# A change to a kernel

A Trainium2 kernel in raw Bass. Each change is traced through the code before it is run; then its result is given, and at the end why.

## The inputs

From the reference program:

~~~python
D_MODEL = 1024
BATCH = 1
SEQ = 512
DEPTH = 1
HEAD_DIM = 64
A_HEADS = D_MODEL // 128
B_HEADS = D_MODEL // 256
C_HEADS = D_MODEL // 256
A_DIM = A_HEADS * HEAD_DIM
B_DIM = B_HEADS * HEAD_DIM
C_DIM = C_HEADS * HEAD_DIM
D_MIX = A_DIM + B_DIM + C_DIM
IN_SPLITS = (A_DIM, A_DIM, A_DIM, A_HEADS, 2 * B_DIM, B_DIM, B_HEADS, B_HEADS, B_DIM, C_DIM, C_DIM, C_DIM, C_DIM)
IN_WIDTH = 3 * A_DIM + A_HEADS + 4 * B_DIM + 2 * B_HEADS + 4 * C_DIM
Q_BLOCK = 128
MLSTM_CHUNK = 64
HGRN_CHUNK = 16
MLSTM_CONV = 4
FFN_CONV = 3
D_FF = ((8 * D_MODEL // 3 + 255) // 256) * 256
EPS = 1e-6
ROPE_THETA = 10000.0
NORM_EPS = 1e-6
DIFF_HEADS = 4
DIFF_HEAD_DIM = 64
DIFF_V_DIM = 2 * DIFF_HEAD_DIM
DIFF_WIDTH = DIFF_HEADS * DIFF_V_DIM
DIFF_QK_COLS = DIFF_HEADS * 2 * DIFF_HEAD_DIM
MLA_HEADS = 4
MLA_NOPE = 128
MLA_ROPE = 64
MLA_V = 128
MLA_Q_RANK = 384
MLA_KV_RANK = 256
MLA_WIDTH = MLA_HEADS * MLA_V
IN_COLS = sum(SPLIT_SIZES)
_drawn_inputs = setup_inputs
def setup_inputs(seed=0):
    out = dict(first_inputs(seed))
    for name, value in second_inputs(seed + 1).items():
        if name != "x":
            out[name + "_2"] = value
    return out
def setup_inputs(seed=0):
    import zlib
    import numpy as np
    out = dict(_drawn_inputs(seed))
    spreads = {}
    factors = {'a_q_g': 5.184,
     'a_k_g': 5.099,
     'out_g': 4.174,
     'norm_ffn_g': 4.647,
     'ffn_conv_b': 4.396,
     'norm_in_2': 3.403,
     'diff_lambda_q1_2': 43.584,
     'diff_lambda_q2_2': 8.0,
     'diff_lambda_k2_2': 8.0,
     'diff_subln_2': 22.538,
     'mla_q_norm_2': 8.0,
     'mla_kv_norm_2': 8.0,
     'diff_lambda_k1_2': 8.0}
    for name, (base, spread) in spreads.items():
        noise = np.random.default_rng([zlib.crc32(name.encode()), seed]).standard_normal(out[name].shape)
        drawn = base * np.exp(spread * noise) if base else spread * noise
        out[name] = __import__('jax').numpy.asarray(drawn.astype(out[name].dtype))
    for name, factor in factors.items():
        out[name] = (out[name] * factor).astype(out[name].dtype)
    return out
~~~

## The kernel

This version passes the check below. Parts that the changes do not touch are left out, as marked.

~~~python
from contextlib import ExitStack
import numpy as np
import concourse.bass as bass
from concourse import mybir
F32 = mybir.dt.float32
F32R = mybir.dt.float32r
BF16 = mybir.dt.bfloat16
I32 = mybir.dt.int32
ACT = mybir.ActivationFunctionType
ALU = mybir.AluOpType
AX = mybir.AxisListType
P = 128
T = 512
NB = T // P
D = 1024
KD = D // P
HD = 64
AH, BH, CH = 8, 4, 4
LC = 16
NC = T // LC
DFF = 2816
FT = DFF // P
FHALF = (12, FT - 12)
HSLOT = 14
EPS = 1e-6
NEG = -1e30
LAMBDA_INIT = 0.2
MLA_SCALE = 192.0 ** -0.5
SLOT = 2048
KIB = 1024
OFF_AQ, OFF_AK, OFF_AV, OFF_AF, OFF_BQK, OFF_BV, OFF_BI, OFF_BF, OFF_BO, OFF_CQ, OFF_CF, OFF_CI, OFF_CG, _ = (
# ... lines 32 to 34 left out
PCOL = {}
# ... lines 36 to 40 left out
NPC = sum(n for _, n in PCOL.values())
CCOL = {}
# ... lines 43 to 45 left out
NCC = sum(n for _, n in CCOL.values())
def constant_table():
    t = np.zeros((P, NCC), np.float32)
    r, c = np.arange(P)[:, None], np.arange(P)[None, :]
    def put(name, value):
        at, n = CCOL[name]
        t[:value.shape[0], at:at + n] = value
# ... lines 53 to 63 left out
    half = np.arange(0, 64, 2, dtype=np.float32)
    freq = np.float32(10000.0) ** (-half / np.float32(64))
    put("freq", np.tile(freq, 4)[:, None].astype(np.float32))
# ... lines 67 to 69 left out
def two_blocks(nc, x_d, w_in_d, b_in_d, w_gate_d, w_out_d, w_up_d, w_down_d, pos_d, w_in2_d, lam_d, w_uq_d, w_ukv_d,
               w_pd_d, w_pm_d, w_out2_d, g_mix_d, g_fin_d, par_d, con_d, out_d):
    ctx = ExitStack()
    with ctx:
        base = 1152
        def sb(name, shape, dt, kib):
            return nc.alloc_sbuf_tensor_at(name, shape, dt, offset=base + int(round(kib * KIB)))
        def sem(name):
            return ctx.enter_context(nc.semaphore(name))
# ... lines 79 to 83 left out
        zeros_ready = sem("zeros_ready")
        x_rs, x_gain, x_h, x_mm, h_hi, h_lo = (sem(n) for n in ("x_rs", "x_gain", "x_h", "x_mm", "h_hi", "h_lo"))
        lb_d, lb_e, nbcf_ready, mask_ready = (sem(n) for n in ("lb_d", "lb_e", "nbcf_ready", "mask_ready"))
        gate_ln, gate_m, gate_rows, gate_cols, gate_cols_out, negC_ready = (
# ... lines 88 to 129 left out
        M = 104
        xtok = sb("xtok", [P, NB, D], F32, M + 28)
        htok = sb("htok", [P, NB, D], F32, M + 44)
        zeros = sb("zeros", [P, T], BF16, M + 113.75)
        sqx = sb("sqx", [P, NB, D], F32, M + 12)
        gmix = sb("gmix", [P, D], F32, M)
        U = sb("U", [P, HD, NC], F32, M)
# ... lines 137 to 164 left out
        PM = [sb(f"PM{i}", [P, 1280], F32, M + 5 * i) for i in range(2)]
# ... lines 166 to 225 left out
        ring = [ctx.enter_context(nc.psum_tensor(f"ring{i}", [P, T], F32)) for i in range(2)]
        bank = [ctx.enter_context(nc.psum_tensor(f"bank{i}", [P, T], F32)) for i in range(6)]
        def cc(name, r=slice(0, P)):
            at, n = CCOL[name]
            return con[r, at:at + n]
        def pc(name, i=0, n=1, r=slice(0, P)):
            return par[r, PCOL[name][0] + i:PCOL[name][0] + i + n]
        ident = cc("ident")
        sm_at = [0]
        def sm(n):
            at = sm_at[0]
            sm_at[0] += n
            assert sm_at[0] <= 300
            return small[:, at:at + n]
# ... lines 240 to 261 left out
        def chunk(name, *areas):
            parts, at = [], 0
            for sources in areas:
                if not isinstance(sources, list):
                    sources = [sources]
                nk, n = sources[0].shape[1], sum(src.shape[2] for src in sources)
                parts.append((at, nk, n, sources))
                at += nk * n
            assert at <= SLOT
            chunk_of[name] = len(chunks)
            chunks.append((name, parts, at))
# ... lines 273 to 275 left out
        def tile(name, of=None):
            tile_at[name] = len(tiles)
            tiles.append(name)
            if of is not None:
                last_use[chunk_of[of]] = len(tiles) - 1
# ... lines 281 to 291 left out
        def stage(*s):
            order.append(s)
        POOL_GAIN = (1, 2)
# ... lines 295 to 301 left out
        def in_chunk(name, at):
            chunk(name, k_in[:, :, at:at + 256])
# ... lines 304 to 316 left out
        def in_tile(kind, i, of):
            tile((kind, i), of)
            stage(kind, i)
# ... lines 320 to 325 left out
        def attend(n):
            for _ in range(n):
                stage("hg_att", next(att))
# ... lines 329 to 347 left out
        def each(kind, p, parts):
            for i in parts:
                stage(kind, p, i)
# ... lines 351 to 396 left out
        for half in range(2):
            chunk(f"wo_b{half}", k_out[:, 4:8, 512 * half:512 * half + 512])
        for half in range(2):
            chunk(f"wo_a{half}", k_out[:, 0:4, 512 * half:512 * half + 512])
        fox = [(qb, h) for qb in range(NB) for h in range(AH)]
        def attention(name, heads, norm, fill_at):
            n = NB * heads
            for u in range(n + 7):
                if u < n:
                    stage(name + "_s", u)
                if name == "dif" and 1 <= u < n + 1:
                    stage(name + "_c", u - 1)
                if 2 <= u < n + 2:
                    stage(name + "_t", u - 2)
                if 3 <= u < n + 3:
                    stage(name + "_v", u - 3)
                    if (u - 3) % heads == heads - 1:
                        stage(norm + "_n", (u - 3) // heads)
                if u >= 5 and (u - 5) % heads == heads - 1 and (u - 5) // heads < NB:
                    tile((norm, (u - 5) // heads))
                    stage(norm, (u - 5) // heads)
# ... lines 418 to 426 left out
        def wo_b(*js):
            return [("wo_b", j, f"wo_b{j // 4}") for j in js]
        attention("fox", AH, "ya", {
            1: [("a_v", 1, "a_v0")], 4: [("a_v", 3, "a_v1")], 5: [("yb", 0), ("yb", 1)], 6: [("y_split", 0)], 7: [("y_split", 1)],
            8: [("y_split", 2)], 9: [("y_split", 3)], 10: wo_b(0), 13: wo_b(1), 17: wo_b(2), 21: wo_b(3), 26: wo_b(4), 34: wo_b(5, 6),
            37: wo_b(7)})
        for j in range(KD):
            tile(("wo_a", j), f"wo_a{j // 4}")
            stage("wo_a", j)
            stage("n_sq", 0, j)
            if j < KD // 2:
                stage("n_split", 0, j)
        stage("n_last", 0)
        for j in range(KD // 2, KD):
            stage("n_split", 0, j)
        def up_pair(c):
            for kind, at in (("gate", 0), ("up", DFF)):
                chunk(f"{kind}{c}", k_up[:, :, at + 256 * c:at + 256 * c + 256])
                for i in (2 * c, 2 * c + 1):
                    tile((kind, i), f"{kind}{c}")
                    stage(kind, i)
                    if (kind, i) == ("gate", 0):
                        stage("n_sum", 0)
        def down_half(half):
            k0, nk = half * FHALF[0], FHALF[half]
            for j in range(KD):
                chunk(f"down{half}{j}", k_down[:, k0:k0 + nk, P * j:P * j + P])
                tile(("down", half, j), f"down{half}{j}")
                stage("down", half, j)
                if (half, j) == (0, 2):
                    stage("rope_tables")
                if half == 1:
                    stage("n_sq", 1, j)
                    stage("n_split", 1, j)
                    if j == KD - 1:
                        stage("n_last", 1)
        for c in range(FT // 2):
            up_pair(c)
            if 2 * c == FHALF[0]:
                down_half(0)
        stage("hid_flush")
        down_half(1)
        def in2_chunk(name, *areas):
            chunk(name, *[[k_in2[:, :, at:at + n] for at, n in area] for area in areas])
        for kind, at in (("dq", OFF_DQ), ("dk", OFF_DK), ("dv", OFF_DV)):
            for c in range(2):
                in2_chunk(f"{kind}{c}", [(at + 256 * c, 256)])
            for i in range(4):
                in_tile(kind, i, f"{kind}{i // 2}")
                if (kind, i) == ("dq", 0):
                    stage("n_sum", 1)
                if (kind, i) == ("dk", 3):
                    stage("rs_col")
        for c in range(2):
            in2_chunk(f"dg{c}", [(OFF_DG + 256 * c, 256)])
        in2_chunk("cq0", [(OFF_CQ2, 256)])
        in2_chunk("cq1", [(OFF_CQ2 + 256, P)], [(OFF_KR, 64)] * 2)
        in2_chunk("ckv", [(OFF_CKV, 256)])
        chunk("uqn", *[k_uq[:, :, h, 0:128] for h in range(4)])
        chunk("uqr", [k_uq[:, :, h, 128:192] for h in range(4)])
        chunk("ukv", k_ukv)
        for c in range(2):
            in2_chunk(f"mg{c}", [(OFF_MG + 256 * c, 256)])
        dif = mla = [(qb, h) for qb in range(NB) for h in range(4)]
        lats = [("lat", i, ("cq0", "cq0", "cq1", "ckv", "ckv")[i]) for i in range(5)]
        attention("dif", 4, "yd", {
            0: [("dg", 0, "dg0")], 1: [("dg", 1, "dg0")], 2: [("dg", 2, "dg1")], 3: [("dg", 3, "dg1"), ("gate_act", "dg")],
            4: lats[0:1], 5: lats[1:2], 7: lats[2:3], 8: [("kr", 0, "cq1")], 9: [("lat_norm", 0)], 10: lats[3:4], 11: [("lat_t", 0)],
            12: lats[4:5], 13: [("lat_norm", 1)], 15: [("lat_t", 1)],
            18: [("qn", i, "uqn") for i in range(4)] + [("qr", 0, "uqr"), ("qr", 1, "uqr")]
            + [(kind, i, "ukv") for kind in ("kn", "mv") for i in range(4)],
            20: [("mg", i, f"mg{i // 2}") for i in range(4)]})
        for c in range(4):
            chunk(f"gd{c}", k_in2[:, :, OFF_GD + 256 * c:OFF_GD + 256 * c + 256])
            chunk(f"gm{c}", k_in2[:, :, OFF_GM + 256 * c:OFF_GM + 256 * c + 256])
            chunk(f"pj{c}", k_pd[:, :, 256 * c:256 * c + 256], k_pm[:, :, 256 * c:256 * c + 256])
        attention("mla", 4, "ym", {2: [("gate_act", "mg"), ("gd", 0, "gd0")], 7: [("gd", 1, "gd0")], 12: [("gm", 0, "gm0")]})
        for c in range(4):
            for kind, of in (("gd", f"gd{c}"), ("gm", f"gm{c}")):
                for i in (2 * c, 2 * c + 1):
                    if c >= 1 or (kind, i) == ("gm", 1):
                        in_tile(kind, i, of)
                    stage(kind + "_act", i)
            for kind in ("pd", "pm"):
                for i in (2 * c, 2 * c + 1):
                    in_tile(kind, i, f"pj{c}")
        stage("m_flush")
        for c in range(4):
            chunk(f"w_out2{c}", k_out2[:, :, 256 * c:256 * c + 256])
            for i in range(2):
                tile(("out", c, i), f"w_out2{c}")
                stage("out", c, i)
                if c == 3:
                    stage("final", i)
        def upto(name):
            return tile_at[name] + 1
        def bank_free(name):
            return ring_free[tile_at[name] % 2]
        def drains(name):
            return tile_at[name] // 2 + 1
        def at_ring(name):
            return ring[tile_at[name] % 2]
        def v3(ap, b):
            return ap.rearrange("p (a b) -> p a b", b=b)
        def nslot(i, j):
            return (j + KD // 2) % KD if i == 0 else j
        def x_bank(b, half):
            return (ring + bank)[2 * b + half]
        def nrm_bank(n):
            return bank[4 if n >= 1 else 1]
        def score(b):
            return (bank[1][:, 0:T], bank[2][:, 0:T - P], bank[5][:, 0:T - 2 * P], bank[2][:, T - P:T])[b]
        HG = {("u", p, b): p * NB + b for p in range(2) for b in range(NB)}
        block = ctx.enter_context(nc.Block())
        @block.sync
        def _(sp):
            x_b = x_d.rearrange("(b p) d -> p b d", p=P)
            for b in range(NB):
                sp.dma_start(xtok[:, b, :], x_b[:, b, :]).then_inc(x_in[b], 16)
                if b == 0:
                    sp.dma_start(con[:, 0:P + 1], con_d[:, 0:P + 1]).then_inc(con_in, 16)
                    sp.dma_start(gmix[:], g_mix_d.partition_broadcast(P)).then_inc(gmix_in, 16)
            for c, (name, parts, n) in enumerate(chunks):
                if name == "wo_b0":
                    sp.wait_ge(hg_done, 2)
                    sp.dma_start(xres[:], x_b).then_inc(xres_in, 16)
                if c >= 2:
                    sp.wait_ge(split_done, c - 1)
                for at, nk, w, sources in parts:
                    dst = raw[c % 2][:, at:at + nk * w].rearrange("p (k n) -> p k n", k=nk)
                    col = 0
                    for src in sources:
                        sp.dma_start(dst[:, :, col:col + src.shape[2]], src).then_inc(raw_in[c % 2], 16)
                        col += src.shape[2]
                if c == 1:
                    sp.dma_start(par[:], par_d).then_inc(par_in, 16)
                    sp.dma_start(con[:, P + 1:], con_d[:, P + 1:]).then_inc(con_rest_in, 16)
                    for i, (at, w) in enumerate(((OFF_AV, 512), (OFF_BV, 256), (OFF_CI, 256))):
                        to = (0, 512, 768)[i]
                        sp.dma_start(bias_t[:, to:to + w], b_in_d[at:at + w].partition_broadcast(P)).then_inc(bias_in, 16)
                    sp.dma_start(lamv[:].rearrange("p a b -> p (a b)"), lam_d.partition_broadcast(P)).then_inc(lam_in, 16)
                if name == "gate3":
                    sp.dma_start(posI[:], pos_d.partition_broadcast(P)).then_inc(pos_in, 16)
            sp.wait_ge(tile_done, upto(("pm", KD - 1)))
            sp.dma_start(gfin[:], g_fin_d.partition_broadcast(P)).then_inc(gfin_in, 16)
            for b in range(NB):
                sp.wait_ge(out_dve if b % 2 else out_act, b // 2 + 1)
                sp.dma_start(out_d.rearrange("(b p) d -> p b d", p=P)[:, b, :], xo[:, b, :]).then_inc(out_done, 16)
            sp.wait_ge(out_done, 16 * NB)
        @block.gpsimd
        def _(pool):
            pool.wait_ge(gmix_in, 16)
            for b in POOL_GAIN:
                pool.wait_ge(x_in[b], 16)
                pool.tensor_tensor(htok[:, b, :], xtok[:, b, :], gmix[:], ALU.mult).then_inc(x_gain, 1)
            landed = [0, 0]
            for c, (name, parts, n) in enumerate(chunks):
                landed[c % 2] += 16 * sum(len(sources) for _, _, _, sources in parts)
                pool.wait_ge(raw_in[c % 2], landed[c % 2])
                if c >= 3:
                    pool.wait_ge(tile_done, last_use[c - 3] + 1)
                pool.tensor_scalar(whi[c % 3][:, 0:n], raw[c % 2][:, 0:n], 1.0, 0.0, ALU.mult, ALU.add).then_inc(hi_done, 1)
                pool.wait_ge(hi_done, c + 1)
                pool.tensor_tensor(wlo[c % 3][:, 0:n], raw[c % 2][:, 0:n], whi[c % 3][:, 0:n].bitcast(F32),
                                   ALU.subtract).then_inc(split_done, 1)
        @block.tensor
        def _(pe):
            def weights(of, part=0):
                c = chunk_of[of]
                at, nk, n, _ = chunks[c][1][part]
                pe.wait_ge(split_done, c + 1)
                return [w[c % 3][:, at:at + nk * n].rearrange("p (k n) -> p k n", k=nk) for w in (whi, wlo)]
            def product(out, pairs, last=True, before=None):
                for n, ((ah, al), (bh, bl)) in enumerate(pairs):
                    if before is not None:
                        before(n)
                    pe.matmul(out, ah, bh, start=(n == 0), stop=False)
                    pe.matmul(out, ah, bl, start=False, stop=False)
                    mm = pe.matmul(out, al, bh, start=False, stop=(last and n == len(pairs) - 1))
                return mm
            def open_bank(name):
                n = tile_at[name]
                if n >= 2:
                    pe.wait_ge(ring_free[n % 2], n // 2)
                return ring[n % 2]
            def channels(name, of, col, acts, nk=KD, part=0, before=None, turn=0):
                out = open_bank(name)
                wh, wl = weights(of, part)
                ah, al = acts
                pairs = [((wh[:, k, col:col + P], wl[:, k, col:col + P]), (ah[:, (k + turn) % KD, :], al[:, (k + turn) % KD, :]))
                         for k in range(nk)]
                product(out[:], pairs, before=before).then_inc(tile_done, 1)
            def tokens(name, of, i, acts):
                out = open_bank(name)
                wh, wl = weights(of)
                ah, al = acts
                for s in range(2):
                    b = 2 * i + s
                    pairs = [((ah[:, k, b * P:b * P + P], al[:, k, b * P:b * P + P]), (wh[:, k, :], wl[:, k, :])) for k in range(KD)]
                    mm = product(out[:, 256 * s:256 * s + 256], pairs)
                mm.then_inc(tile_done, 1)
            def keep_warm(n):
                for _ in range(n):
                    pe.matmul(x_bank(NB - 1, 1)[:], zeros[:, 0:P], zeros[:], start=True, stop=True)
            pe.wait_ge(zeros_ready, 1)
            keep_warm(15)
            act = (hH, hL)
            for s in order:
                kind = s[0]
                if kind == "x":
                    b, half = s[1:]
                    pe.wait_ge(con_in, 16)
                    pe.wait_ge(x_h, b + 1)
                    out = x_bank(b, half)
                    for j in range(4):
                        mm = pe.transpose(out[:, j * P:j * P + P], htok[:, b, (4 * half + j) * P:(4 * half + j + 1) * P], ident)
                    mm.then_inc(x_mm, 1)
                    if half == 1 and b < NB - 1:
                        keep_warm((4, 2, 0)[b])
                elif kind in ("c_f", "c_q", "c_g", "b_o", "gates"):
                    def split(k):
                        if k % (KD // 2) == 0:
                            pe.wait_ge(h_lo, 2 * NB - 1 + k // (KD // 2))
                    if kind == "c_f":
                        channels(s, f"c_f{s[1]}", 0, act, before=split if s[1] == 0 else None)
                    else:
                        channels(s, kind, P * s[1], act)
                elif kind in ("b_qk", "a_q", "a_k"):
                    channels((kind, s[1]), f"{kind}{s[1] // 2}", P * (s[1] % 2), act)
                elif kind in ("c_i", "b_v"):
                    tokens((kind, s[1]), kind, s[1], act)
                elif kind == "a_v":
                    tokens((kind, s[1]), f"a_v{s[1] // 2}", s[1] % 2, act)
                elif kind == "gate_cols":
                    pe.wait_ge(gate_rows, 2)
                    for n, src in enumerate((g1, g3)):
                        for b in range(NB):
                            mm = pe.transpose(bank[2][:, 16 * n + 4 * b:16 * n + 4 * b + 4], src[32:36, b * P:b * P + P],
                                              con[32:36, 32:36])
                    mm.then_inc(gate_cols, 1)
                elif kind == "hg_att":
                    j = s[1]
                    n = LC - 1 - j
                    pe.wait_ge(hg_a, n + 1)
                    first = 0 if n == 0 else j
                    row = CCOL["win"][0] + LC - 1 - j
                    for p in range(2):
                        mm = pe.matmul(v3(bank[p][0:64, :], LC)[:, :, first:], con[:, row:row + 64],
                                       v3(Ab[n % 2][:, p, :], LC)[:, :, first:], start=(n == 0), stop=(n == LC - 1))
                    mm.then_inc(hg_a_used, 1)
                elif kind == "hg_kdT":
                    p = s[1]
                    pe.wait_ge(hg_q, 1)
                    for b in range(NB):
                        mm = pe.transpose(bank[4 + p][:, b * P:b * P + P], kd[:, p, 8 * b:8 * b + 8, :], ident)
                    mm.then_inc(hg_kdT_mm, 1)
                elif kind == "hg_rep":
                    p, hh = s[1:]
                    n = 2 * p + hh
                    pe.wait_ge(hg_att_s, 2)
                    if n == 0:
                        pe.wait_ge(gate_cols_out, 1)
                    if n >= 2:
                        pe.wait_ge(hg_dm, n - 1)
                    pe.matmul(bank[2 + hh][:], cc("rep", slice(32 * hh, 32 * hh + LC)), attS[32 * hh:32 * hh + LC, p, :],
                              start=True, stop=True).then_inc(hg_rep_mm, 1)
                elif kind == "hg_u":
                    p, b = s[1:]
                    n = HG["u", p, b]
                    pe.wait_ge(hg_kdT_s, 2)
                    pe.wait_ge(hg_vx, n + 1)
                    if n >= 2:
                        pe.wait_ge(hg_u_s, n - 1)
                    for hh in range(2):
                        mm = pe.matmul(bank[4 + n % 2][64 * hh:64 * hh + 64, :], kdT[:, p, b, 64 * hh:64 * hh + 64],
                                       Vx[2 * (n % 2) + hh][:], start=True, stop=True)
                    mm.then_inc(hg_u_mm, 1)
                elif kind == "hg_o":
                    p = s[1]
                    pe.wait_ge(hg_scan, p + 1)
                    pe.wait_ge(hg_dm, 2 * p + 2)
                    if p == 1:
                        pe.wait_ge(nrm_rs, 1)
                    for hh in range(2):
                        r = slice(64 * hh, 64 * hh + 64)
                        for b in range(NB):
                            pe.matmul(bank[p][r, b * P:b * P + P], ci[:, b, (2 * p + hh) * HD:(2 * p + hh + 1) * HD],
                                      Dm[hh][:, b, :], start=True, stop=False)
                            for c in range(max(8 * b, 1), 8 * b + 8):
                                mm = pe.matmul(bank[p][r, c * LC:c * LC + LC], U[r, :, c - 1], cq[r, p, c, 0:LC],
                                               start=False, stop=(c == 8 * b + 7))
                    mm.then_inc(hg_o_mm, 1)
                elif kind in ("hg_y", "qk_norm"):
                    n = s[1] + (2 if kind == "qk_norm" else 0)
                    pe.wait_ge(nrm_sq, n + 1)
                    if n == 1:
                        pe.wait_ge(hg_u_s, 2 * NB)
                    if n >= 2:
                        pe.wait_ge(nrm_rs, n)
                    pe.matmul(nrm_bank(n)[:], cc("blk"), scr[n % 2][:], start=True, stop=True).then_inc(nrm_mm, 1)
                elif kind == "ml":
                    h = s[1]
                    r = slice(64 * (h % 2), 64 * (h % 2) + 64)
                    if h == 0:
                        pe.wait_ge(hg_done, 2)
                        pe.wait_ge(hg_dm, 4)
                        pe.wait_ge(hg_u_s, 2 * NB)
                        pe.wait_ge(qkB_ready, 1)
                        pe.wait_ge(gate_rows, 2)
                    if h >= 1:
                        pe.wait_ge(ml_w, 4 * h)
                    pe.matmul(bank[0][:], con[32:36, 32 + h:33 + h].broadcast_to([4, P]), g2[32:36, :],
                              start=True, stop=True).then_inc(ml_m_mm, 1)
                    for b in range(NB):
                        if h >= 1:
                            pe.wait_ge(ml_p, 4 * h)
                        pe.matmul(score(b), qkB[r, 2 + h // 2, b * P:b * P + P], qkB[r, h // 2, b * P:T],
                                  start=True, stop=True).then_inc(ml_s_mm, 1)
                elif kind == "ml_o":
                    h = s[1]
                    pe.wait_ge(ml_p, 4 * h + 4)
                    if h >= 1:
                        pe.wait_ge(ml_o_s, h)
                    for tb in range(NB):
                        for b in range(tb + 1):
                            at = (0, 512, 896, 1152)[b] + (tb - b) * P
                            mm = pe.matmul(bank[3][:, 65 * tb:65 * tb + 65], PM[h % 2][:, at:at + P], bv[:, b, h, :],
                                           start=(b == 0), stop=(b == tb))
                    mm.then_inc(ml_o_mm, 1)
                elif kind == "yb":
                    p = s[1]
                    out = open_bank(("yb", p))
                    pe.wait_ge(yb_n, 1)
                    for b in range(NB):
                        mm = pe.transpose(out[:, b * P:b * P + P], onB[:, b, 2 * p:2 * p + 2, :], ident)
                    mm.then_inc(tile_done, 1)
                elif kind == "fox_s":
                    u = s[1]
                    qb, h = fox[u]
                    n = (qb + 1) * P
                    r = slice(64 * (h % 2), 64 * (h % 2) + 64)
                    if qb == 0:
                        pe.wait_ge(qk_done, 4 + h // 2 + 1)
                    if u == 0:
                        pe.wait_ge(negC_ready, 3)
                        pe.wait_ge(mask_ready, 3)
                        pe.wait_ge(ml_p, 16)
                        pe.wait_ge(ml_o_s, 4)
                    if u >= 2:
                        pe.wait_ge(fox_e, u - 1)
                    out = bank[u % 2]
                    pe.matmul(out[:, 0:n], qT[r, h // 2, qb * P:qb * P + P], kT[r, h // 2, 0:n], start=True, stop=False)
                    pe.matmul(out[:, 0:n], selb[:, h:h + 1].broadcast_to([P, P]), negB[:, 0:n], start=False, stop=False)
                    pe.matmul(out[:, qb * P:n], identb[:], maskb[:], start=False, stop=True).then_inc(fox_s_mm, 1)
                elif kind == "fox_t":
                    u = s[1]
                    qb, h = fox[u]
                    pe.wait_ge(fox_e, u + 1)
                    if u >= 2:
                        pe.wait_ge(fox_pt, u - 1)
                    for b in range(qb + 1):
                        mm = pe.transpose(bank[2 + u % 2][:, b * P:b * P + P], Pf[u % 2][:, b * P:b * P + P], ident)
                    mm.then_inc(fox_t_mm, 1)
                elif kind == "fox_v":
                    u = s[1]
                    qb, h = fox[u]
                    pe.wait_ge(fox_pt, u + 1)
                    if u == 0:
                        pe.wait_ge(nrm_rs, 10)
                    if qb % 2 == 0 and h % 4 == 0:
                        of = ("a_v", 2 * (h // 4) + qb // 2)
                        pe.wait_ge(bank_free(of), drains(of))
                    if h == 0:
                        if qb >= 2:
                            pe.wait_ge(fox_o_free, qb - 1)
                    for b in range(qb + 1):
                        mm = pe.matmul(bank[4 + qb % 2][:, HD * h:HD * h + HD], PTs[u % 2][:, b * P:b * P + P],
                                       av[:, b, HD * h:HD * h + HD], start=(b == 0), stop=(b == qb))
                    mm.then_inc(fox_v_mm, 1)
                elif kind == "ya":
                    qb = s[1]
                    out = open_bank(("ya", qb))
                    pe.wait_ge(ya_n, qb + 1)
                    for j in range(4):
                        mm = pe.transpose(out[:, j * P:j * P + P], on[:, 2 * j:2 * j + 2, :], ident)
                    mm.then_inc(tile_done, 1)
                elif kind == "wo_b":
                    j = s[1]
                    if j == 0:
                        pe.wait_ge(y_lo, 4)
                        pe.wait_ge(xres_in, 16)
                    out = open_bank(s)
                    wh, wl = weights(f"wo_b{j // 4}")
                    col = P * (j % 4)
                    product(out[:], [((wh[:, k, col:col + P], wl[:, k, col:col + P]), (hH[:, 4 + k, :], hL[:, 4 + k, :])) for k in range(4)],
                            last=False)
                    for b in range(NB):
                        mm = pe.matmul(out[:, b * P:b * P + P], xres[:, b, j * P:j * P + P], ident, start=False, stop=(b == NB - 1))
                    mm.then_inc(tile_done, 1)
                elif kind == "wo_a":
                    j = s[1]
                    if j == 0:
                        pe.wait_ge(y_lo, 4 + NB)
                    channels(s, f"wo_a{j // 4}", P * (j % 4), act, nk=4)
                elif kind == "n_sum":
                    i = s[1]
                    pe.wait_ge(n_acc, (KD - 1) * (i + 1))
                    if i == 0:
                        pe.wait_ge(fox_e, len(fox))
                    pe.matmul(bank[0][:], cc("ones"), sacc[:], start=True, stop=True).then_inc(n_mm, 1)
                elif kind == "rs_col":
                    pe.wait_ge(n_rs, 2)
                    for b in range(NB):
                        mm = pe.matmul(bank[5][:, b:b + 1], rsn[:, b * P:b * P + P], con[:, 0:1], start=True, stop=True)
                    mm.then_inc(col_mm, 1)
                elif kind in ("gate", "up"):
                    def first(k):
                        pe.wait_ge(n_lo, k + 1)
                    channels(s, f"{kind}{s[1] // 2}", P * (s[1] % 2), act, before=first if s == ("gate", 0) else None, turn=KD // 2)
# ... lines 846 to 848 left out
                    def first(k):
                        pe.wait_ge(hid_lo, k0 + k + 1)
# ... lines 851 to 855 left out
                    def first(k):
                        pe.wait_ge(n_lo, KD + k + 1)
# ... lines 858 to 896 left out
                elif kind == "dif_s":
# ... lines 898 to 903 left out
                    for m in range(2):
                        r = slice(64 * m, 64 * m + 64)
                        if 2 * u + m - 1 > 0:
                            pe.wait_ge(dif_e, 2 * u + m - 1)
                        pe.matmul(bank[m][:, 0:n], dq[r, h, qb * P:qb * P + P], dk[r, h, 0:n], start=True, stop=False)
                        pe.matmul(bank[m][:, qb * P:n], identb[:], maskb[:], start=False, stop=True).then_inc(dif_s_mm, 1)
                elif kind == "dif_t":
                    u = s[1]
# ... lines 912 to 918 left out
                elif kind in ("dif_v", "mla_v"):
# ... lines 920 to 925 left out
                    if h == 0:
                        if qb >= 2:
                            pe.wait_ge(o_free, qb - 1)
                    if u == 0 and name == "dif":
                        pe.wait_ge(bank_free(("dv", 3)), drains(("dv", 3)))
                    for b in range(qb + 1):
# ... lines 932 to 941 left out
                elif kind == "mla_s":
# ... lines 943 to 952 left out
                    out = bank[u % 2]
                    pe.matmul(out[:, 0:n], qn[:, h, qb * P:qb * P + P], kn[:, h, 0:n], start=True, stop=False)
                    pe.matmul(out[:, 0:n], qr[r, h // 2, qb * P:qb * P + P], kr[r, 0:n], start=False, stop=False)
                    pe.matmul(out[:, qb * P:n], identb[:], maskb[:], start=False, stop=True).then_inc(mla_s_mm, 1)
                elif kind == "mla_t":
                    u = s[1]
# ... lines 959 to 975 left out
                    def first(k):
                        pe.wait_ge(m_lo, k + 1)
# ... lines 978 to 987 left out
        def _(act):
            steps = [0]
            def step():
                steps[0] += 1
                return steps[0]
            loaded = ["natural_log_exp_and_others"]
            act.preload_act_table_set(loaded[0])
            def A(out, src, func, **more):
                home = {ACT.Exp: "natural_log_exp_and_others", ACT.Ln: "natural_log_exp_and_others", ACT.Silu: "silu_and_others",
                        ACT.Sin: "silu_and_others", ACT.Sigmoid: "sigmoid_and_others"}.get(func)
                if home is not None and home != loaded[0]:
                    loaded[0] = home
                    act.preload_act_table_set(home)
                return act.activation(out, src, func, **more)
            for s in order:
# ... lines 1003 to 1012 left out
                elif kind == "x":
                    b, half = s[1:]
                    act.wait_ge(x_mm, 2 * b + half + 1)
                    A(hH[:, 4 * half:4 * half + 4, b * P:b * P + P], v3(x_bank(b, half)[:], P), ACT.Identity).then_inc(h_hi, 1)
                elif kind == "params":
                    act.wait_ge(par_in, 16)
# ... lines 1019 to 1141 left out
                elif kind == "n_split":
                    i, j = s[1:]
                    if i == 0 and j == KD // 2:
                        act.wait_ge(tile_done, upto(("wo_a", KD - 1)))
                    A(hH[:, nslot(i, j), :], xT[:, j, :], ACT.Identity, scale=pc(("g_ffn", "g_in2")[i], j)).then_inc(n_hi, 1)
# ... lines 1147 to 1299 left out
        def _(dve):
            steps = [0]
            def step():
                steps[0] += 1
                return steps[0]
            TT, TS, STT, CP = dve.tensor_tensor, dve.tensor_scalar, dve.scalar_tensor_tensor, dve.tensor_copy
            def wide(ap, n):
                return ap.unsqueeze(2).broadcast_to([ap.shape[0], ap.shape[1], n])
            def low(hi, full, dst):
                return TT(dst, full, hi.bitcast(F32), ALU.subtract)
            dve.memset(zeros[:], 0.0).then_inc(zeros_ready, 1)
            for s in order:
                kind = s[0]
# ... lines 1313 to 1321 left out
                elif kind == "x":
                    b, half = s[1:]
                    k = slice(4 * half, 4 * half + 4)
                    dve.wait_ge(h_hi, 2 * b + half + 1)
                    low(hH[:, k, b * P:b * P + P], v3(x_bank(b, half)[:], P), hL[:, k, b * P:b * P + P]).then_inc(h_lo, 1)
                elif kind == "params":
                    dve.wait_ge(par_in, 16)
# ... lines 1329 to 1555 left out
                elif kind == "fox_s":
# ... lines 1557 to 1559 left out
                    dve.wait_ge(fox_s_mm, u + 1)
                    dve.tensor_reduce(nmx[:, u % 4:u % 4 + 1], bank[u % 2][:, 0:n], AX.X, ALU.max, negate=True).then_inc(fox_m, 1)
                elif kind == "fox_t":
                    u = s[1]
# ... lines 1564 to 1748 left out
                elif kind == "dif_s":
# ... lines 1750 to 1752 left out
                    for m in range(2):
                        dve.wait_ge(dif_s_mm, 2 * u + m + 1)
                        dve.tensor_reduce(nmx[:, 2 * (u % 2) + m:2 * (u % 2) + m + 1], bank[m][:, 0:n], AX.X, ALU.max,
                                          negate=True).then_inc(dif_m, 1)
                elif kind == "dif_c":
                    u = s[1]
# ... lines 1759 to 1769 left out
                elif kind == "mla_s":
# ... lines 1771 to 1773 left out
                    dve.wait_ge(mla_s_mm, u + 1)
                    dve.tensor_reduce(nmx[:, u % 4:u % 4 + 1], bank[u % 2][:, 0:n], AX.X, ALU.max, negate=True).then_inc(mla_m, 1)
                elif kind == "mla_t":
                    u = s[1]
# ... lines 1778 to 1866 left out
def kernel(**inputs):
# ... lines 1868 to 1872 left out
    w_in, b_in = a["w_in"][0], a["b_in"][0]
    par = _np.zeros((P, NPC), _np.float32)
    def cols(name, v):
        at, n = PCOL[name]
        par[:, at:at + n] = v.reshape(n, P).T
# ... lines 1878 to 1891 left out
    cols("b_fconv", a["ffn_conv_b"][0])
    w_gate = _np.zeros((P, KD, P), _np.float32)
    for row, at, n in ((0, OFF_AF, AH), (32, OFF_BI, BH), (64, OFF_BF, BH)):
        w_gate[:, :, row:row + n] = w_in[:, at:at + n].reshape(KD, P, n).transpose(1, 0, 2)
# ... lines 1896 to 1904 left out
    for name, v in send:
        v = _np.ascontiguousarray(v)
        arrays[f"in_{name}"] = v
        args.append(nc.dram_tensor(f"in_{name}", v.shape, _mybir.dt.from_np(v.dtype), kind="ExternalInput").ap())
    args.append(nc.dram_tensor("out_0", (T, D), F32, kind="ExternalOutput").ap())
# ... lines 1910 to 1913 left out
~~~

## The check

Each version is built for the chip and then run in the instruction-level simulator with its race detector on. The run must end, and the outputs must be finite and agree with the reference within bounds. A version can fail by a data race, a semaphore race, a deadlock, NaN or inf, wrong values, a read of memory that it has not written, or a refusal by the build. The simulator fills memory that was never written with NaN and refuses most reads of bytes that still belong to an earlier tile. The race detector takes semaphore waits and drains, with what follows from them, as order. Queue order serves between TensorE's matmuls and transposes, except in the row-tile case below; on another engine it does not order a compute instruction's write after an earlier compute instruction's read, whatever the distance. It also counts as data races, when nothing orders them, two engines on one PSUM bank and 32-partition quadrant, reads included; two matmuls from different row tiles of one tiling mode into one bank and quadrant; and two Pool instructions in which different Q7 cores both read or both write the same 16 partitions, the cores being counted from each operand's start partition. A wait on an engine's compute instruction covers its earlier compute instructions. Most reads of SBUF or PSUM bytes last written under another tensor's name are refused, padding included.

## Change 1, to the kernel above

~~~diff
--- before.py
+++ after.py
@@ -641,8 +641,8 @@
                     for j in range(4):
                         mm = pe.transpose(out[:, j * P:j * P + P], htok[:, b, (4 * half + j) * P:(4 * half + j + 1) * P], ident)
                     mm.then_inc(x_mm, 1)
-                    if half == 1 and b < NB - 1:
-                        keep_warm((4, 2, 0)[b])
+                    if half == 1:
+                        keep_warm((6, 4, 2, 10)[b])
                 elif kind in ("c_f", "c_q", "c_g", "b_o", "gates"):
                     def split(k):
                         if k % (KD // 2) == 0:
~~~

### Trace

1. The diff has one hunk, in the tensor engine's `x` stage. The guard `if half == 1 and b < NB - 1:` becomes `if half == 1:`. The counts `(4, 2, 0)[b]` become `(6, 4, 2, 10)[b]`. The code touched is `keep_warm`, which reads `zeros` and writes the bank `x_bank(NB - 1, 1)`. No semaphore, shape or pool changes.

2. Which bank does `keep_warm` write? `x_bank(b, half)` returns `(ring + bank)[2 * b + half]`, and `NB = T // P` = 4. So `x_bank(3, 1)` is index 7 of `ring0, ring1, bank0..bank5`, which is `bank[5]`. Each call issues `pe.matmul(x_bank(NB - 1, 1)[:], zeros[:, 0:P], zeros[:], start=True, stop=True)`. The output is 128 partitions by 512 fp32 columns, 2048 bytes per partition: the whole bank in all four quadrants.

3. Are the operands legal and written? `zeros` is a BF16 `[P, T]` tensor. `dve.memset(zeros[:], 0.0).then_inc(zeros_ready, 1)` writes it, and the tensor engine runs `pe.wait_ge(zeros_ready, 1)` before its first warm-up. The form is the same as in the 15 opening matmuls, bf16 by bf16 into fp32 PSUM. Whether another tensor overlays `zeros` at M + 113.75 KiB during the `x` stages depends on allocations left out, but the counts at b = 0 and 1 already read it there. The tuple has four entries for b = 0..3, so indexing is in range.

4. First trip, b = 0, half = 1. The transposes fill `x_bank(0, 1)` = `ring[1]`, `x_mm` reaches 2, then six zero matmuls go to `bank[5]`. Does anyone else hold `bank[5]` then? Among the printed `x` code its only other user is stage (3, 1), whose readers wait for `x_mm >= 8`. Nothing meets the six writes.

5. Middle trips, b = 1 and b = 2. The writes number 4 and 2, again to `bank[5]`, while the transposes have gone to indices 3 (`bank[1]`) and 5 (`bank[3]`). The later real write by `pe.transpose` for (3, 1) comes after them on the same engine, with the same full 128-row tile. The Trainium skill's page on the PSUM states that matmuls start and complete in program order, so PSUM writes land in issue order. These trips are harmless apart from time.

6. Last trip, b = 3, half = 1, which formerly issued no warm-up. Four transposes write `bank[5]` columns 0..511 from `htok[:, 3, 512:1024]`, and `mm.then_inc(x_mm, 1)` brings `x_mm` to 8. The new line then issues ten zero matmuls into that same `bank[5]`. Is there any wait between the increment and the first of the ten? `keep_warm` has no `wait_ge`, and the branch has none after `mm.then_inc`. None separates them.

7. Who reads `bank[5]` meanwhile? The scalar engine runs `act.wait_ge(x_mm, 2 * b + half + 1)`, which is 8, then reads `x_bank(b, half)[:]` = `bank[5]` into `hH[:, 4:8, 384:512]`, incrementing `h_hi` to 8. The vector engine waits `h_hi` for 8 and reads `v3(x_bank(b, half)[:], P)`, again `bank[5]`, to form `hL`. The semaphore value 8 orders the transposes before both reads, but says nothing about later matmuls. The first waits on `h_lo` in the tensor stream are in `split`, called in a later `c_f` stage, after the ten matmuls have been issued.

8. Could the reads be ordered after the ten matmuls by something else? `x_mm` is attached to the last transpose, not to the last warm-up, so no. Ordered before? That would need the tensor engine to wait on `h_hi` or `h_lo`, and it does not. So tensor writes and scalar and vector reads of all four quadrants of one bank are unordered, both on the same bytes and as a bank conflict.

9. What about the values? Whichever reads come late see zeros in place of half of block 3's transposed input, so `hH` or `hL` would be wrong and finite. That shows only in an output comparison, while the unordered pair exists on every schedule and is met right at the start. Lines left out in the other engines' `x_rs` and gain code do not add a tensor-engine wait inside this printed branch.

10. Weighing: the extra counts for b = 0, 1, 2 are sound. The fault is the dropped `b < NB - 1`, which lets ten zero-writing matmuls land on `bank[5]` just as it becomes live data. The race comes first, and wrong values would follow from it. The forecast is a data race on `bank[5]` between the tensor engine and the scalar or vector engine.

Verdict before the run: it fails with a data race (chance of passing: 2 in 100).

### Result

The version failed with a data race.

~~~text
PsumBankConflict: PSUM bank conflict (core 0): Activation READ(bank5) and the earlier PE WRITE(bank5) both use PSUM bank 7, partitions 0-31, and nothing orders them: the earlier instruction is PE instruction #69 and engine Activation is only synchronized with PE instructions through #59.
Prior Instruction I-960 :  PE Matmult out=[dt.float32@bank5_set:[[512, 128], [1, 512]]] in=[dt.bfloat16@zeros_67_set:[[512, 128], [1, 512]], dt.bfloat16@zeros_67_set:[[512, 128], [1, 128]]] start_tensor_calc=True stop_tensor_calc=True tile_size=(128, 128) tile_position=(0, 0) 
Current Instruction I-7237 : ACT Activation wait:S[x_mm]>=8 out=[dt.float32r@act_hi_57_set+2432:[[4096, 128], [512, 4], [1, 128]]] in=[dt.float32@bank5_set:[[512, 128], [1, 512]], 0, 1, 0] func=ActivationFunctionType.Identity  update:S[h_hi]++1
~~~

## Trying a fix

Steps 6 to 8 found this: PE #69 is the tenth warm-up, while Activation, with `x_mm>=8`, is ordered only through #59, the last transpose. The last trip needs a drained bank: `ring[0]`, whose two readers `h_lo >= 1` covers, because DVE waited on `h_hi`.

~~~diff
--- before.py
+++ after.py
@@ -626,7 +626,7 @@
                     mm = product(out[:, 256 * s:256 * s + 256], pairs)
                 mm.then_inc(tile_done, 1)
-            def keep_warm(n):
+            def keep_warm(n, out=x_bank(NB - 1, 1)):
                 for _ in range(n):
-                    pe.matmul(x_bank(NB - 1, 1)[:], zeros[:, 0:P], zeros[:], start=True, stop=True)
+                    pe.matmul(out[:], zeros[:, 0:P], zeros[:], start=True, stop=True)
             pe.wait_ge(zeros_ready, 1)
             keep_warm(15)
@@ -642,6 +642,9 @@
                         mm = pe.transpose(out[:, j * P:j * P + P], htok[:, b, (4 * half + j) * P:(4 * half + j + 1) * P], ident)
                     mm.then_inc(x_mm, 1)
-                    if half == 1:
-                        keep_warm((6, 4, 2, 10)[b])
+                    if half == 1 and b < NB - 1:
+                        keep_warm((6, 4, 2)[b])
+                    elif half == 1:
+                        pe.wait_ge(h_lo, 1)
+                        keep_warm(10, x_bank(0, 0))
                 elif kind in ("c_f", "c_q", "c_g", "b_o", "gates"):
                     def split(k):
~~~

The ten last warm-ups now leave `bank5` alone and write `ring[0]` after both of its block readers. The new wait needs only the first transpose group, already issued, so it should not deadlock. The first projection tile opens `ring[0]` later on the same engine with `start=True`, so the zeros do not survive. The remaining risk is a left-out tensor that overlays `zeros` and is written before these later reads finish; that seems unlikely. Chance of passing: 88 in 100.

The patched version passed the check.

The run confirms that no race is left, on `bank5` or on `ring[0]`, and no deadlock; the patched version was not run on a chip. The patch cures the fault and keeps all four counts. It adds a wait for `h_lo` 1 before the last ten. That nothing overlays `zeros` rested on left-out lines; the run shows no such fault. Neither hunk was tested alone.

## Why change 1 failed

The rule that decides the case is that two engines may not access one PSUM bank and 32-partition quadrant without order, reads included. It stands in the check and on the Trainium skill's PSUM page. Before the change, the term `b < NB - 1` of the guard kept warm-ups off `bank[5]` once it held data.

A chip is exposed too: overlap raises `PSUM_COLLISION`, and late readers would get zeros (not run).

The trace in hindsight. The forecast was right, and by the real cause; steps 6 to 8 decided it and hold. The result settles that Activation's read is unordered with the tenth warm-up. Vector's read of the same bank, named in step 7, is likely racing as well but is not in the message. The wrong values of step 9 were not seen, as the run ended at the race; the patched version does not have them, since its last warm-ups go to a bank already read. Step 3 left the overlay of `zeros` open on left-out lines; the patched version also reads `zeros` after block 3's transposes, and it passed.

To carry over. When dummy matmuls are added or a guard on them is widened, check for each trip whether their target bank holds data that another engine may still read, and, if so, whether a wait on the readers' semaphore comes before the first dummy write; an increment on an earlier instruction does not cover later ones.
